# A change to a kernel

A Trainium2 kernel in raw Bass for eight cores. Each change is traced through the code before it is run; then its result is given, and at the end why.

## The inputs

From the reference program:

~~~python
D_MODEL = 1024
BATCH = 8
SEQ = 2048
DEPTH = 1
CHUNK = 64
D_PLE = 256
D_A = 512
H_A = 4
DK_A = D_A // H_A
DV_A = D_A // H_A
D_B = 512
H_B = 4
DK_B = (D_B // 2) // H_B
DV_B = D_B // H_B
GLA_RANK = 16
GLA_TAU = 16
NORM_EPS = 1e-6
IN_WIDTHS = (D_A, D_A, D_A, D_A,
             H_B * DK_B, H_B * DK_B, D_B, D_B,
             GLA_RANK,
             D_MODEL, D_MODEL)
D_IN = 4 * D_A + 2 * H_B * DK_B + 2 * D_B + GLA_RANK + 2 * D_MODEL
def setup_inputs(seed: int = 0) -> dict:
    key = jax.random.key(seed)
    ks = jax.random.split(key, 18)
    f32 = jnp.float32
    nrm = lambda k, shape, s: jax.random.normal(k, shape, f32) * s
    return {
        "x": nrm(ks[0], (BATCH, SEQ, D_MODEL), 1.0),
        "p": nrm(ks[1], (DEPTH, BATCH, SEQ, D_PLE), 1.0),
        "w_in": nrm(ks[2], (DEPTH, D_MODEL, D_IN), D_MODEL ** -0.5),
        "lb_logits": nrm(ks[3], (DEPTH + 1, D_A), 0.5),
        "w_gla_up": nrm(ks[4], (DEPTH, GLA_RANK, H_B * DK_B), GLA_RANK ** -0.5),
        "b_gla": nrm(ks[5], (DEPTH, H_B * DK_B), 0.1),
        "norm_pre": 1.0 + nrm(ks[6], (DEPTH, D_MODEL), 0.02),
        "norm_post": 1.0 + nrm(ks[7], (DEPTH, D_MODEL), 0.02),
        "head_norm_a": 1.0 + nrm(ks[8], (DEPTH, D_A), 0.02),
        "head_norm_b": 1.0 + nrm(ks[9], (DEPTH, D_B), 0.02),
        "w_branch_a": nrm(ks[10], (DEPTH, D_A, D_MODEL), D_A ** -0.5),
        "w_branch_b": nrm(ks[11], (DEPTH, D_B, D_MODEL), D_B ** -0.5),
        "w_out": nrm(ks[12], (DEPTH, D_MODEL, D_MODEL), D_MODEL ** -0.5),
        "w_ple": nrm(ks[13], (DEPTH, D_PLE, D_MODEL), D_PLE ** -0.5),
        "w_ple_gate": nrm(ks[14], (DEPTH, D_MODEL, D_MODEL), D_MODEL ** -0.5),
        "norm_ple": 1.0 + nrm(ks[15], (DEPTH, D_MODEL), 0.02),
    }
~~~

## The kernel

This version passes the check below. Parts that the changes do not touch are left out, as marked.

~~~python
import contextlib
import math
import numpy as np
import concourse.bass as bass
import concourse.mybir as mybir
from concourse.alu_op_type import AluOpType as ALU
from concourse.bass_utils import run_bass_kernel_spmd
F32 = mybir.dt.float32
BF16 = mybir.dt.bfloat16
AF = mybir.ActivationFunctionType
T = 2048
D = 1024
# ... lines 13 to 15 left out
def first_block(hh):
    return 2 * hh if hh < 8 else 16 + (hh - 8)
def u_index(G):
    return G if G < 16 else G - 1
def build_nc():
# ... lines 21 to 28 left out
    wz_d = din("w_z", [128, 16384])
# ... lines 30 to 41 left out
    with contextlib.ExitStack() as st:
        banks = [st.enter_context(nc.psum_tensor("bank%d" % i, [128, 512], F32)) for i in range(8)]
        def sem(name):
            return st.enter_context(nc.semaphore(name))
# ... lines 46 to 52 left out
        def at(name, off, shape, dt):
# ... lines 54 to 59 left out
            elif len(shape) == 3:
# ... lines 61 to 75 left out
        Wza = at("Wza", BX, [8, 8, 128], BF16)
        Wzb = at("Wzb", BX + 16384, [8, 8, 128], BF16)
# ... lines 78 to 111 left out
        xC2 = [at("xC%d" % i, HT + 4096 * i, [1024], F32) for i in range(2)]
# ... lines 113 to 121 left out
        def xC(t):
            return xCl[t - 12] if t >= 12 else xC2[t % 2]
        def yo(t):
            return yol[t - 12] if t >= 12 else yo2[t % 2]
# ... lines 126 to 149 left out
        d_ident, d_wup, d_mc, d_m01, d_vecs = [sem("d_" + n) for n in ("ident", "wup", "mc", "m01", "vecs")]
        d_x = [[sem("d_x%d%d" % (s, c)) for c in range(4)] for s in range(4)]
        d_wq, d_wf, d_wgt = [[sem("d_%s%d" % (n, i)) for i in range(2)] for n in ("wq", "wf", "wgt")]
        d_wv = sem("d_wv")
        d_wbqk, d_wbg, d_wbv, d_wba = [sem("d_wb" + n) for n in ("qk", "g", "v", "a")]
        d_wza, d_wzb, d_wout, d_wg = [[sem("d_%s%d" % (n, i)) for i in range(2)] for n in ("wza", "wzb", "wout", "wg")]
        d_stg = [sem("d_stg%d" % i) for i in range(2)]
        d_wple, d_gpost, d_gple = sem("d_wple"), sem("d_gpost"), sem("d_gple")
        d_pT = [sem("d_pT%d" % i) for i in range(2)]
        d_xc = [sem("d_xc%d" % i) for i in range(2)]
        d_xl = [sem("d_xl%d" % i) for i in range(4)]
        v_x1 = sem("v_x1")
        d_kt = [sem("d_kt%d" % i) for i in range(2)]
        d_x1T = [sem("d_x1T%d" % i) for i in range(2)]
        d_out = [sem("d_out%d" % i) for i in range(2)]
        g_const, v_lbd, a_lbt, v_c, a_lnc, v_const, v_s0 = [
            sem(n) for n in ("g_const", "v_lbd", "a_lbt", "v_c", "a_lnc", "v_const", "v_s0")]
        v_xsq, g_xsq = sem("v_xsq"), sem("g_xsq")
        a_xsq, p_ssq, a_xln, a_xrs, v_hT = [sem(n) for n in ("a_xsq", "p_ssq", "a_xln", "a_xrs", "v_hT")]
        p_q, p_f, p_a, p_z, p_g = [sem(n) for n in ("p_q", "p_f", "p_a", "p_z", "p_g")]
        a_q, a_f, a_aT, a_ez, a_ln, a_E, a_N, a_dec, a_g = [
            sem(n) for n in ("a_q", "a_f", "a_aT", "a_ez", "a_ln", "a_E", "a_N", "a_dec", "a_g")]
        g_qz = sem("g_qz")
        v_sc, v_kT, v_cs, v_d, v_qT, v_rr, v_dl = [sem(n) for n in ("v_sc", "v_kT", "v_cs", "v_d", "v_qT", "v_rr", "v_dl")]
        p_v, p_sc, p_o, p_st, p_ss = [sem(n) for n in ("p_v", "p_sc", "p_o", "p_st", "p_ss")]
        v_v, v_smk, v_G, v_u = [sem(n) for n in ("v_v", "v_smk", "v_G", "v_u")]
# ... lines 176 to 183 stand in the diff
            return (2 * p, 2 * p + 1) if p >= 0 else (None, None)
        def early_e(t):
            return t + 4 if 8 <= t <= 11 else None
        block = st.enter_context(nc.Block())
        @block.sync
        def _(sp):
            sp.dma_start(out=vecs, in_=vecs_d).then_inc(d_vecs, 16)
            for c in range(4):
                sp.dma_start(out=xT[0][:, 2 * c:2 * c + 2, :], in_=xT_d[0, :, 2 * c:2 * c + 2, :]).then_inc(d_x[0][c], 16)
            sp.wait_ge(d_wq[0], 16)
            sp.dma_start(out=mask01, in_=mask01_d).then_inc(d_m01, 16)
            sp.dma_start(out=maskc, in_=maskc_d).then_inc(d_mc, 16)
            def x_slice(s):
                for c in range(4):
                    if s == 1:
                        sp.wait_ge(d_wq[1], 16)
                    else:
                        sp.wait_ge(v_hT, 8 * (s - 2) + 2 * c + 2)
                        sp.wait_ge(d_wv, 16)
                    sp.dma_start(out=xT[s % 2][:, 2 * c:2 * c + 2, :],
                                 in_=xT_d[s, :, 2 * c:2 * c + 2, :]).then_inc(d_x[s][c], 16)
            def keys_turned(j, s, b):
                sp.wait_ge(v_kT, j + 1)
                if s >= 2:
                    sp.wait_ge(p_st, 4 * (s - 1))
                sp.dma_start_transpose(out=kt(s)[:, :, b, :], in_=kT[s % 2][:, b, :]).then_inc(d_kt[s % 2], 16)
            def staged(n):
                if n < 2:
                    sp.wait_ge(v_hT, 24)
                else:
                    sp.wait_ge(g_wab, n - 1)
                sp.dma_start(out=stage[n % 2], in_=wab_d[:, (n + 4) % 8, :]).then_inc(d_stg[n % 2], 16)
# ... lines 216 to 220 left out
            for p in range(14):
                hh = p + 2
                s, i = divmod(hh, 2)
                j0 = first_block(hh)
                if hh < 8:
                    keys_turned(j0, s, 2 * i)
                    keys_turned(j0 + 1, s, 2 * i + 1)
                else:
                    keys_turned(j0, s, i)
                if 5 <= p < 9:
                    staged(2 * (p - 5))
                    staged(2 * (p - 5) + 1)
            sp.wait_ge(p_v, 32)
            sp.dma_start(out=gpost_bc, in_=gpost_d.partition_broadcast(128).rearrange("p a b -> p (a b)")).then_inc(d_gpost, 16)
            sp.wait_ge(p_o, 32)
            sp.dma_start(out=gple_bc, in_=gple_d.partition_broadcast(128).rearrange("p a b -> p (a b)")).then_inc(d_gple, 16)
            def x1_turned(t):
# ... lines 238 to 245 stand in the diff
                if t >= 2:
# ... lines 247 to 253 stand in the diff
                sp.dma_start(out=xC(t), in_=x_d[t * 128:(t + 1) * 128, :]).then_inc(d_xl[t - 12], 16)
                if t == 12:
                    x1_turned(11)
                if t < 14:
                    sp.wait_ge(v_out, 2 * (t - 1))
                    sp.dma_start(out=out_d[(t - 2) * 128:(t - 1) * 128, :], in_=yo(t - 2)).then_inc(d_out[t % 2], 16)
            for t in range(12, 16):
                for hf in range(2):
                    hs = slice(hf * 512, (hf + 1) * 512)
                    sp.wait_ge(v_out, 2 * t + hf + 1)
                    sp.dma_start(out=out_d[t * 128:(t + 1) * 128, hs], in_=yo(t)[:, hs]).then_inc(d_out[t % 2], 16)
            sp.wait_ge(d_out[0], 16 * 10)
            sp.wait_ge(d_out[1], 16 * 10)
        @block.gpsimd
        def _(pool):
# ... lines 269 to 282 left out
            def state_in(G):
# ... lines 284 to 289 left out
                if G >= 2:
                    pool.wait_ge(p_o, G - 1)
# ... lines 292 to 294 left out
            def o_normed(G):
                S, tt = divmod(G, 4)
                pool.wait_ge(a_rs, G + 1)
                pool.wait_ge(v_u, G + 1)
                if G >= 24:
                    pool.wait_ge(g_wab, 8)
                pool.tensor_tensor(out=oT[S][:, :, tt * 128:(tt + 1) * 128], in0=u[G % 4], in1=rstd[G % 2],
                                   op=ALU.mult).then_inc(g_oT, 1)
            def scaled_rows(n):
# ... lines 304 to 312 left out
                pool.tensor_scalar(out=o_, in0=stage[n % 2], scalar1=sc, scalar2=0.0, op0=ALU.mult,
                                   op1=ALU.add).then_inc(g_wab, 1)
            def summed(n):
# ... lines 316 to 318 left out
                if s == 0:
                    pool.wait_ge(v_u, 28)
                elif s == 1:
                    pool.wait_ge(v_u, 32)
                else:
                    pool.wait_ge(p_y, 8 * (s - 1))
                pool.tensor_tensor(out=ypT[s % 2][:, fb, :], in0=ta[n % 2], in1=tb[n % 2], op=ALU.add).then_inc(g_yp, 1)
# ... lines 326 to 333 left out
                        pool.wait_ge(d_x[s][k // 2], 16)
                    pool.tensor_tensor(out=hT[s][:, k, :], in0=xT[s % 2][:, k, :], in1=xT[s % 2][:, k, :],
                                       op=ALU.mult).then_inc(g_xsq, 1)
            for p in range(0, 14):
                G0, G1 = tiles_of(p)
                hh = p + 2
                s, i = divmod(hh, 2)
                j0 = first_block(hh)
                if p == 4:
                    pool.wait_ge(v_hT, 32)
                    pool.dma_start(out=WBa.rearrange("p a b -> p (a b)"), in_=wB_d[:, 12288:12544]).then_inc(d_wba, 16)
                    pool.dma_start(out=WBqk.rearrange("p a b c -> p (a b c)"), in_=wB_d[:, 4096:8192]).then_inc(d_wbqk, 16)
                    pool.dma_start(out=WBg.rearrange("p a b c -> p (a b c)"), in_=wB_d[:, 8192:12288]).then_inc(d_wbg, 16)
                    pool.dma_start(out=WBv.rearrange("p a b -> p (a b)"), in_=wB_d[:, 0:4096]).then_inc(d_wbv, 16)
# ... lines 348 to 360 stand in the diff
                    o_normed(G0 - 3)
                state_in(G0)
                if p < 2:
                    x_squares_g(p + 2)
                state_in(G1)
                if 6 <= p < 10:
                    scaled_rows(2 * (p - 6))
                    scaled_rows(2 * (p - 6) + 1)
            for p in (14, 15):
                G0, G1 = tiles_of(p)
                n0 = 4 * (p - 14)
                if p == 14:
                    o_normed(G0 - 4)
                    o_normed(G0 - 3)
# ... lines 375 to 379 left out
                    pool.wait_ge(p_o, 28)
# ... lines 381 to 386 left out
                summed(n0 + 2)
                if p == 14:
                    state_in(G1 + 1)
                else:
                    pool.wait_ge(p_v, 32)
                    pool.dma_start(out=Wple.rearrange("p a b -> p (a b)"), in_=wple_d).then_inc(d_wple, 16)
                    pool.wait_ge(p_o, 32)
                    pool.dma_start(out=Wg[:, 4:8].rearrange("p a b -> p (a b)"), in_=wg_d[:, 4096:8192]).then_inc(d_wg[1], 16)
                    for h in range(2):
                        pool.dma_start(out=pT[h], in_=pT_d[h]).then_inc(d_pT[h], 16)
                summed(n0 + 3)
            o_normed(30)
            o_normed(31)
# ... lines 400 to 405 stand in the diff
                    power(ste[ne % 2][:, 3:4], ste[ne % 2][:, 2:3], v_em, ne + 1, g_er)
                    ne += 1
                if t in (4, 8):
# ... lines 409 to 414 stand in the diff
                    ne += 1
                summed(9 + 2 * t)
            power(ste[ne % 2][:, 3:4], ste[ne % 2][:, 2:3], v_em, ne + 1, g_er)
            for t in range(12, 16):
                power(sty[t % 2][:, 3:4], sty[t % 2][:, 2:3], v_ym, t + 1, g_yr)
        @block.scalar
        def _(act):
            def x_squares(s, ks):
                for k in ks:
                    if k % 2 == 0:
                        act.wait_ge(d_x[s][k // 2], 16)
                    act.activation(out=hT[s][:, k, :], in_=xT[s % 2][:, k, :], func=AF.Square).then_inc(a_xsq, 1)
            def x_log(s):
# ... lines 428 to 434 left out
            def q_gate(j, e, bank):
# ... lines 436 to 438 left out
                elif j >= 4:
                    act.wait_ge(v_qT, j - 3)
                act.activation(out=qs[e], in_=bankf(bank), func=AF.Silu).then_inc(a_q, 1)
            def f_gate(j, e, bank):
# ... lines 443 to 445 left out
                elif j >= 4:
# ... lines 447 to 462 left out
            def q_k_B(j, bq, bk):
                act.wait_ge(p_q, j + 1)
                act.wait_ge(v_qT, j)
                act.activation(out=qs[0], in_=bankf(bq), func=AF.Copy).then_inc(a_q, 1)
# ... lines 467 to 480 left out
            def tile_decays(s):
                nb = 4 if s < 4 else 2
                f = 1 if s % 4 == 0 else 0
                act.wait_ge(v_dl, s + 1)
                if s >= 2:
                    act.wait_ge(v_G, 4 * (s - 1))
                    act.wait_ge(g_U, u_index(4 * (s - 1) - 1))
                act.activation(out=dec[s % 2][:, 0:nb, f:4], in_=dl[s % 2][:, 0:nb, f:4], func=AF.Exp,
                               scale=1.0 if s < 4 else -1.0 / 16).then_inc(a_dec, 1)
            def out_gate(gb, bank):
                s, h = divmod(gb, 4)
                act.wait_ge(p_g, gb + 1)
                if s >= 2:
# ... lines 494 to 500 stand in the diff
            def o_log(G):
                act.wait_ge(p_ss, G + 1)
                if G >= 2:
                    act.wait_ge(g_oT, G - 1)
                act.activation(out=rstd[G % 2], in_=bank4(7), func=AF.Ln, scale=1.0 / 128, bias=epsc[:, 0:1]).then_inc(a_rl, 1)
            def o_rstd(G):
                act.wait_ge(a_rl, G + 1)
                act.activation(out=rstd[G % 2], in_=rstd[G % 2], func=AF.Exp, scale=-0.5).then_inc(a_rs, 1)
            act.wait_ge(v_lbd, 1)
            act.activation(out=lbt, in_=lbd, func=AF.Tanh, scale=0.5).then_inc(a_lbt, 1)
            act.wait_ge(v_c, 1)
            act.activation(out=lnc1, in_=c1, func=AF.Ln).then_inc(a_lnc, 1)
            x_squares(0, range(8))
# ... lines 514 to 551 left out
            o_squares(0)
# ... lines 553 to 557 left out
            o_squares(1)
            for p in range(1, 14):
                G0, G1 = tiles_of(p)
                hh = p + 2
                s, i = divmod(hh, 2)
                j0 = first_block(hh)
                bk = [(r + p) % 3 for r in range(3)]
                if hh < 8:
                    f_gate(j0, 0, 0)
                    f_gate(j0 + 1, 1, 1)
                    if i == 0:
                        tile_decays(s - 1)
                    log_A(j0, 0, 2 * i)
                    log_A(j0 + 1, 1, 2 * i + 1)
                    o_log(G0 - 2)
                    o_rstd(G0 - 2)
                    if p == 2:
                        x_log(3)
                        x_rstd(3)
# ... lines 577 to 584 stand in the diff
                    out_gate(2 * hh + 1, 1)
                    if p == 1:
                        x_squares(3, range(0, 4))
                else:
                    if i == 0:
                        low_rank(s, bk[2])
                    q_k_B(j0, bk[0], bk[1])
                    if p == 6:
                        tile_decays(3)
                    log_B(j0, i, bk[2])
                    o_log(G0 - 2)
                    o_rstd(G0 - 2)
                    o_log(G0 - 1)
                    o_rstd(G0 - 1)
                    decays_B(j0)
                    o_squares(G0)
                    if i == 1:
                        tile_decays(s)
                    out_gate(2 * hh, bk[0])
                    out_gate(2 * hh + 1, bk[2])
                o_squares(G1)
# ... lines 606 to 615 left out
            for p in (14, 15):
# ... lines 617 to 622 left out
                o_squares(G0)
                sum_gates(n0 + 1)
                sum_gates(n0 + 2)
                o_squares(G1)
# ... lines 627 to 630 left out
            def y_square(t, hf):
                act.wait_ge(p_y, 2 * t + hf + 1)
                if t >= 1 or hf:
                    act.wait_ge(a_ysq, 2 * t + hf)
                if t >= 2:
                    act.wait_ge(v_ym, t - 1)
                act.activation(out=junk_y, in_=bankf(y_banks(t)[hf]), func=AF.Square, scale=1.0 / 32,
                               accum_out=sty[t % 2][:, hf:hf + 1]).then_inc(a_ysq, 1)
            def y_squares(t):
                y_square(t, 0)
                y_square(t, 1)
            def e_squares(t, n):
                for hf in range(2):
                    act.wait_ge(p_e, 2 * n + hf + 1)
                    if n >= 1 or hf:
                        act.wait_ge(a_esq, 2 * n + hf)
                    if n >= 2:
                        act.wait_ge(v_em, n - 1)
                    act.activation(out=junk_e, in_=bankf(5 + hf), func=AF.Square, scale=1.0 / 32,
                                   accum_out=ste[n % 2][:, hf:hf + 1]).then_inc(a_esq, 1)
# ... lines 651 to 673 stand in the diff
                act.wait_ge(p_gt, 2 * t + hf + 1)
                if t >= 1:
                    act.wait_ge(v_out, 2 * (t - 1) + hf + 1)
                act.activation(out=tg[:, hf * 512:(hf + 1) * 512], in_=bankf(gate_banks(t)[hf]),
                               func=AF.Sigmoid).then_inc(a_gt, 1)
            def row_gates(t):
                row_gate(t, 0)
                row_gate(t, 1)
# ... lines 682 to 687 stand in the diff
                y_squares(t)
                sum_gates(8 + 2 * t)
                if early_e(t) is not None:
                    e_squares(early_e(t), ne)
                    ne += 1
                cast_x1(t)
                sum_gates(9 + 2 * t)
            e_squares(11, ne)
            row_gates(11)
            y_squares(12)
            y_square(13, 0)
            cast_x1_halves(12)
            y_square(13, 1)
            y_square(14, 0)
            copy_x1T(12)
# ... lines 703 to 706 left out
            copy_x1T(13)
            cast_x1_halves(14)
            y_square(15, 1)
            copy_x1T(14)
# ... lines 711 to 713 left out
            copy_x1T(15)
# ... lines 715 to 717 left out
        def _(dve):
# ... lines 719 to 729 left out
            def decay_logs(s):
# ... lines 731 to 740 left out
                if s % 4:
                    dve.tensor_tensor(out=l_[:, 0:nb, 0:1], in0=c_[:, 0:nb, 0:1, 0], in1=rr[(s - 1) % 2][:, 0:nb, 3:4],
                                      op=ALU.add)
                dve.tensor_tensor(out=l_[:, 0:nb, 1:4], in0=c_[:, 0:nb, 1:4, 0], in1=r_[:, 0:nb, 0:3],
                                  op=ALU.add).then_inc(v_dl, 1)
            def scan(j, e):
                dve.wait_ge(a_ln, j + 1)
                if j < 16:
                    if j >= 6:
                        dve.wait_ge(v_qT, j - 1)
                    elif j >= 4:
# ... lines 752 to 754 left out
                dve.tensor_tensor_scan(out=cE[e], data0=mask01, data1=lf[e], initial=0.0, op0=ALU.mult,
                                       op1=ALU.add).then_inc(v_sc, 1)
# ... lines 757 to 761 left out
            def q_decayed(j, s, b, e):
                dve.wait_ge(a_E, j + 1)
                dve.wait_ge(a_q, j + 1)
                if s >= 2:
                    dve.wait_ge(p_o, 4 * (s - 1))
# ... lines 767 to 773 left out
            def k_decayed(j, s, b, e):
                dve.wait_ge(a_N, j + 1)
                if s >= 2:
                    dve.wait_ge(p_o, 4 * (s - 1))
                if s < 4:
                    dve.scalar_tensor_tensor(out=kT[s % 2][:, b, :], in0=tf[e], scalar=-1.0, in1=lf[e], op0=ALU.add,
# ... lines 780 to 787 left out
            def mask_scores(G):
                dve.wait_ge(p_sc, G + 1)
                if G >= 2:
                    dve.wait_ge(p_o, G - 1)
                dve.tensor_tensor(out=smk[G % 2], in0=bank4(4), in1=maskc.unsqueeze(1).to_broadcast([128, 4, 128]),
                                  op=ALU.mult).then_inc(v_smk, 1)
            def state(G):
# ... lines 795 to 805 left out
                for b in range(nb):
                    ins = dve.scalar_tensor_tensor(out=Gst[:, b, :], in0=Gst[:, b, :], scalar=dec[S % 2][:, b, tt:tt + 1],
                                                   in1=pst[:, b, :], op0=ALU.mult, op1=ALU.add)
                ins.then_inc(v_G, 1)
            def gate_o(G):
                S, tt = divmod(G, 4)
                dve.wait_ge(p_o, G + 1)
                dve.wait_ge(a_g, 4 * S + 4)
                if G >= 4:
                    dve.wait_ge(g_oT, G - 3)
                dve.tensor_tensor(out=u[G % 4], in0=bank4(5), in1=Gt[S % 2][:, :, tt * 128:(tt + 1) * 128],
                                  op=ALU.mult).then_inc(v_u, 1)
# ... lines 818 to 821 left out
            dve.tensor_scalar(out=c0, in0=lbt, scalar1=0.25, scalar2=0.75, op0=ALU.mult, op1=ALU.add)
            dve.tensor_scalar(out=c1, in0=lbt, scalar1=-0.25, scalar2=0.25, op0=ALU.mult, op1=ALU.add).then_inc(v_c, 1)
# ... lines 824 to 855 left out
            gate_o(0)
# ... lines 857 to 865 left out
            def h_columns(p, place):
                if p in columns and columns[p][1 + place] is not None:
                    h_norm(columns[p][0], range(*columns[p][1 + place]))
            for p in range(1, 14):
                G0, G1 = tiles_of(p)
                hh = p + 2
                s, i = divmod(hh, 2)
                j0 = first_block(hh)
                bk = [(r + p) % 3 for r in range(3)]
                gate_o(G0 - 1)
                state(G0 - 1)
                h_columns(p, 0)
                mask_scores(G0)
                copy_v(G0, 0 if hh < 8 else bk[1])
                h_columns(p, 1)
                block_scan(j0, s, 2 * i if hh < 8 else i, 0)
                if hh < 8:
                    block_scan(j0 + 1, s, 2 * i + 1, 1)
                gate_o(G0)
                state(G0)
                if hh >= 8 and i == 1:
                    decay_logs(s)
                mask_scores(G1)
                copy_v(G1, 1 if hh < 8 else bk[1])
                if hh < 8:
                    k_decayed(j0, s, 2 * i, 0)
                    k_decayed(j0 + 1, s, 2 * i + 1, 1)
                    h_columns(p, 2)
                    q_decayed(j0, s, 2 * i, 0)
                    q_decayed(j0 + 1, s, 2 * i + 1, 1)
                    if i == 1:
                        decay_logs(s)
                else:
                    q_decayed(j0, s, i, 0)
                    k_decayed(j0, s, i, 0)
# ... lines 901 to 907 left out
            gate_o(27)
            state(27)
            for p in (14, 15):
# ... lines 911 to 915 left out
                gate_o(G0)
# ... lines 917 to 921 left out
                gate_o(G1)
# ... lines 923 to 925 left out
            def y_rows(t):
                sY = sty[t % 2]
                b0 = y_banks(t)
                dve.wait_ge(a_ysq, 2 * (t + 1))
                if t >= 2:
                    dve.wait_ge(g_yr, t - 1)
                dve.tensor_scalar(out=sY[:, 2:3], in0=sY[:, 0:1], scalar1=sY[:, 1:2], scalar2=EPS, op0=ALU.add,
                                  op1=ALU.add).then_inc(v_ym, 1)
                if 2 <= t < 12:
                    dve.wait_ge(d_out[t % 2], 16 * (t // 2))
                else:
                    dve.wait_ge(p_ob, 8 if t < 2 else (24 if t < 14 else 32))
                dve.wait_ge(g_yr, t + 1)
                for hf in range(2):
# ... lines 940 to 945 stand in the diff
                        dve.wait_ge(d_xc[t % 2], 16 * (t // 2 + 1))
                    dve.wait_ge(v_yn, 2 * t + hf + 1)
                    dve.tensor_tensor(out=xC(t)[:, hs], in0=xC(t)[:, hs], in1=yo(t)[:, hs],
                                      op=ALU.add).then_inc(v_x1, 1)
            def e_rows(t, n):
                sE = ste[n % 2]
                dve.wait_ge(a_esq, 2 * (n + 1))
                if n >= 2:
                    dve.wait_ge(g_er, n - 1)
                dve.tensor_scalar(out=sE[:, 2:3], in0=sE[:, 0:1], scalar1=sE[:, 1:2], scalar2=EPS, op0=ALU.add,
                                  op1=ALU.add).then_inc(v_em, 1)
                dve.wait_ge(g_er, n + 1)
                if 1 <= t < 12:
                    dve.wait_ge(v_ge, 2 * t)
                if t >= 12:
                    dve.wait_ge(p_ob, 16)
                for hf in range(2):
                    hs = slice(hf * 512, (hf + 1) * 512)
                    dve.scalar_tensor_tensor(out=en(t)[:, hs], in0=bankf(5 + hf), scalar=sE[:, 3:4],
                                             in1=gple_bc[:, hs], op0=ALU.mult, op1=ALU.mult).then_inc(v_en, 1)
            def gated_rows(t, n):
                for hf in range(2):
                    hs = slice(hf * 512, (hf + 1) * 512)
                    dve.wait_ge(a_gt, 2 * t + hf + 1)
# ... lines 970 to 976 stand in the diff
            dve.wait_ge(d_gple, 16)
            ne = 0
            e_at = {}
            for t in range(12):
                if t >= 1:
                    e_rows(t - 1, ne)
                    e_at[t - 1] = ne
                    ne += 1
                    gated_rows(t - 1, e_at[t - 1])
                y_rows(t)
                weigh(8 + 2 * t)
                if early_e(t) is not None:
                    e_rows(early_e(t), ne)
# ... lines 990 to 1004 left out
        def _(pe):
# ... lines 1006 to 1010 left out
            def x_sums(s):
                if s >= 1:
                    pe.wait_ge(a_xln, s)
                for k in range(8):
                    if s == 1 and k >= 4:
                        pe.wait_ge(v_xsq, k - 3)
                    elif k >= 4 and s >= 2:
# ... lines 1018 to 1022 left out
            def project_side_by_side(s, parts):
                for k in range(8):
                    pe.wait_ge(v_hT, 8 * s + k + 1)
                    for W, b, bank, done in parts:
                        ins = pe.matmul(bankf(bank), lhsT=W[:, b, k, :], rhs=hT[s][:, k, :], start=(k == 0),
                                        stop=(k == 7))
                        if k == 7:
                            ins.then_inc(done, 1)
            def project(W, b, s, bank, first=False):
                for k in range(8):
                    if first:
                        pe.wait_ge(v_hT, 8 * s + k + 1)
                    ins = pe.matmul(bankf(bank), lhsT=W[:, b, k, :], rhs=hT[s][:, k, :], start=(k == 0), stop=(k == 7))
                return ins
            def v_rows(G, bank):
                S, tt = divmod(G, 4)
                W = WAv if S < 4 else WBv
                pe.wait_ge(d_wv if S < 4 else d_wbv, 16)
                mm_acc(bankf(bank), [(hT[S % 4][:, k, tt * 128:(tt + 1) * 128], W[:, k, :])
# ... lines 1042 to 1049 left out
            def scores(G):
                S, tt = divmod(G, 4)
                k_, q_, sc = kT[S % 2], qT[S % 2], bank4(4)
                t0 = tt * 128
                pe.wait_ge(v_kT, slice_blocks_done(S))
                pe.wait_ge(v_qT, slice_blocks_done(S))
                if G >= 1:
                    pe.wait_ge(v_smk, G)
                else:
                    pe.wait_ge(v_s0, 1)
                for b in range(4 if S < 4 else 2):
                    h = slice(b, b + 1) if S < 4 else slice(2 * b, 2 * b + 2)
                    pe.matmul(sc[0:64, h, :], lhsT=k_[:, b, t0:t0 + 64], rhs=q_[:, h, t0:t0 + 128], start=True, stop=True)
                    ins = pe.matmul(sc[64:128, h, 64:128], lhsT=k_[:, b, t0 + 64:t0 + 128],
                                    rhs=q_[:, h, t0 + 64:t0 + 128], start=True, stop=True)
                ins.then_inc(p_sc, 1)
            def outputs(G):
# ... lines 1067 to 1070 left out
                if G >= 1:
                    pe.wait_ge(v_u, G)
# ... lines 1073 to 1082 left out
                ins.then_inc(p_o, 1)
# ... lines 1084 to 1109 left out
            pe.wait_ge(a_q, 1)
            project(WAf, 2, 0, 0).then_inc(p_f, 1)
            pe.wait_ge(a_q, 2)
# ... lines 1113 to 1118 left out
            pe.wait_ge(a_q, 3)
            project(WAg, 1, 0, 5).then_inc(p_g, 1)
            pe.wait_ge(d_wgt[1], 16)
            pe.wait_ge(a_q, 4)
# ... lines 1123 to 1125 left out
            scores(0)
            pe.wait_ge(a_f, 5)
            v_rows(0, 0)
            pe.wait_ge(a_g, 1)
            project(WAq, 1, 1, 3).then_inc(p_q, 1)
            pe.wait_ge(a_g, 2)
            outputs(0)
            scores(1)
            pe.wait_ge(a_f, 6)
            v_rows(1, 1)
            pe.wait_ge(a_g, 3)
            states(0)
            pe.wait_ge(a_g, 4)
# ... lines 1139 to 1145 left out
            for p in range(1, 14):
                G0, G1 = tiles_of(p)
                hh = p + 2
                s, i = divmod(hh, 2)
                j0 = first_block(hh)
                bk = [(r + p) % 3 for r in range(3)]
                if hh < 8:
                    pe.wait_ge(a_g, 2 * hh - 1)
                    project(WAf, 2 * i, s, 0, i == 0).then_inc(p_f, 1)
                    pe.wait_ge(a_g, 2 * hh)
                    project(WAf, 2 * i + 1, s, 1).then_inc(p_f, 1)
                    o_sums(G0 - 2)
                    if p == 2:
                        pe.wait_ge(a_q, j0)
                        x_sums(3)
                    scores(G0)
                    pe.wait_ge(a_f, j0 + 1)
                    v_rows(G0, 0)
                    pe.wait_ge(a_q, j0 - 1)
# ... lines 1165 to 1167 left out
                    o_sums(G0 - 1)
                    pe.wait_ge(a_q, j0)
                    if p == 2:
                        pe.wait_ge(a_xln, 4)
                    project(WAq, 2 * i + 1, s, 3).then_inc(p_q, 1)
                    scores(G1)
                    pe.wait_ge(a_f, j0 + 2)
                    v_rows(G1, 1)
                    pe.wait_ge(v_v, G0 + 1)
                    project(WAg, 2 * i, s, 0).then_inc(p_g, 1)
                    outputs(G1)
                    states(G1)
                    pe.wait_ge(v_v, G0 + 2)
                    project(WAg, 2 * i + 1, s, 1).then_inc(p_g, 1)
# ... lines 1182 to 1188 stand in the diff
                                        stop=(k >= 4), skip_group_check=True)
# ... lines 1190 to 1195 stand in the diff
                pe.wait_ge(d_wup, 16)
                pe.wait_ge(a_aT, s - 3)
                pe.matmul(bankf(bk[2]), lhsT=wup[:, i * 128:(i + 1) * 128], rhs=aT, start=True,
                          stop=True).then_inc(p_z, 1)
                o_sums(G0 - 2)
                scores(G0)
                pe.wait_ge(a_f, j0 + 1)
                v_rows(G0, bk[1])
                pe.wait_ge(d_wbg, 16)
                pe.wait_ge(a_q, j0 + 1)
                project(WBg, 2 * i, s % 4, bk[0]).then_inc(p_g, 1)
                o_sums(G0 - 1)
                outputs(G0)
                states(G0)
                scores(G1)
                pe.wait_ge(v_v, G0 + 1)
                v_rows(G1, bk[1])
                pe.wait_ge(a_ez, j0 - 15)
                project(WBg, 2 * i + 1, s % 4, bk[2]).then_inc(p_g, 1)
                outputs(G1)
# ... lines 1216 to 1227 stand in the diff
                ins.then_inc(p_xtr, 1)
            def unit(n, after_v, first=True, rest=True):
                s, fb = divmod(n, 8)
                bu = [unit_bank(n, q) for q in range(4)]
                fc = slice(fb * 128, (fb + 1) * 128)
                if n < 8:
                    pe.wait_ge(d_wza[fb // 4], 16)
                    pe.wait_ge(d_wzb[fb // 4], 16)
                if first:
                    if n == 0:
                        pe.wait_ge(a_g, 32)
                        pe.wait_ge(g_wab, 8)
                    if n % 8 == 0:
                        pe.wait_ge(g_oT, 16 + 4 * (s + 1))
# ... lines 1242 to 1246 left out
                    mm_acc(bankf(bu[0]), [(Wza[:, fb, k, :], hT[s][:, k, :]) for k in range(8)]).then_inc(p_za, 1)
                if not rest:
                    return
                if n >= 1:
                    if after_v:
                        pe.wait_ge(v_yb, n)
                    else:
                        pe.wait_ge(v_ya, n)
                mm_acc(bankf(bu[1]), [(Wzb[:, fb, k, :], hT[s][:, k, :]) for k in range(8)]).then_inc(p_zb, 1)
                if after_v:
                    pe.wait_ge(v_v, 28 + 2 * (n // 4) + (n % 4) // 2 + 1)
                elif n >= 1:
                    pe.wait_ge(v_yb, n)
                mm_acc(bankf(bu[2]), [(Wa[:, k, fc], oT[s][:, k, :]) for k in range(4)]).then_inc(p_oa, 1)
                pe.wait_ge(a_za, n + 1)
                mm_acc(bankf(bu[3]), [(Wb[:, k, fc], oT[4 + s][:, k, :]) for k in range(4)]).then_inc(p_ob, 1)
            for p in (14, 15):
# ... lines 1264 to 1275 stand in the diff
                states(G0)
                unit(n0 + 1, False)
                scores(G1)
                pe.wait_ge(a_zb, n0 + 2)
                v_rows(G1, (2 + 9) % 3)
                unit(n0 + 2, True)
                outputs(G1)
                if p == 14:
                    states(G1)
                unit(n0 + 3, False)
            def y_proj(t, before, halves=(0, 1)):
                b0 = y_banks(t)
                if t % 4 == 0:
                    pe.wait_ge(g_yp, 8 * (t // 4 + 1))
                for hf in halves:
                    if t == 0:
                        pe.wait_ge(d_wout[0], 16)
                        pe.wait_ge(d_wout[1], 16)
                    if before is not None:
                        pe.wait_ge(before[0], before[1] + hf)
                    mm_acc(bankf(b0[hf]), [(ypT[(t // 4) % 2][:, k, (t % 4) * 128:(t % 4 + 1) * 128],
                                            Wout[:, k, hf * 512:(hf + 1) * 512]) for k in range(8)]).then_inc(p_y, 1)
            def e_proj(t, n):
                for hf in range(2):
                    if t == 0:
                        pe.wait_ge(d_wple, 16)
                    pe.wait_ge(d_pT[(t // 4) % 2], 16 * (t // 8 + 1))
                    if n >= 1:
                        pe.wait_ge(v_en, 2 * (n - 1) + hf + 1)
                    mm_acc(bankf(5 + hf), [(pT[(t // 4) % 2][:, k, (t % 4) * 128:(t % 4 + 1) * 128],
# ... lines 1306 to 1315 stand in the diff
                        pe.wait_ge(d_wg[1], 16)
                    pe.wait_ge(before[0], before[1] + hf)
                    mm_acc(bankf(b0[hf]), [(x1T[t % 2][:, k, :], Wg[:, k, hf * 512:(hf + 1) * 512])
                                           for k in range(8)]).then_inc(p_gt, 1)
            pe.wait_ge(v_smk, 32)
            pe.wait_ge(v_G, 31)
            pe.wait_ge(v_u, 32)
            pe.wait_ge(a_sq, 32)
            ne = 0
            for t in range(12):
                if t == 0:
                    o_sums(30)
# ... lines 1328 to 1333 stand in the diff
                y_proj(t, (a_gt, 2 * (t - 1) + 1) if t >= 1 else None)
                unit(8 + 2 * t, False, first=t > 0)
                if early_e(t) is not None:
                    e_proj(early_e(t), ne)
                    ne += 1
                unit(9 + 2 * t, False)
            e_proj(11, ne)
            ne += 1
            gate_proj(11, (v_yn, 2 * 11 + 1))
            y_proj(12, (v_en, 2 * ne - 1))
            pe.wait_ge(v_ya, 32)
            y_proj(13, (v_yb, 31))
            y_proj(14, (a_gt, 2 * 11 + 1), (0,))
            x1_cols(12)
            y_proj(14, (a_gt, 2 * 11 + 1), (1,))
            gate_proj(12, (v_yn, 2 * 12 + 1))
            y_proj(15, (v_yn, 2 * 13 + 1), (0,))
            x1_cols(13)
            y_proj(15, (v_yn, 2 * 13 + 1), (1,))
            x1_cols(14)
            gate_proj(13, (a_gt, 2 * 12 + 1))
            gate_proj(14, (v_yn, 2 * 14 + 1), (0,))
            x1_cols(15)
            gate_proj(14, (v_yn, 2 * 14 + 1), (1,))
            gate_proj(15, (v_yn, 2 * 15 + 1))
# ... lines 1359 to 1433 left out
~~~

## The check

Each version is built for the chip and then run in the instruction-level simulator with its race detector on. The run must end, and the outputs must be finite and agree with the reference within bounds. A version can fail by a data race, a semaphore race, a deadlock, NaN or inf, wrong values, a read of memory that it has not written, or a refusal by the build. The simulator fills memory that was never written with NaN and refuses most reads of bytes that still belong to an earlier tile.

## Change 1, to the kernel above

~~~diff
--- before.py
+++ after.py
@@ -176,8 +176,8 @@
         a_sq, a_rl, a_rs, g_U, g_oT, g_wab = [sem(n) for n in ("a_sq", "a_rl", "a_rs", "g_U", "g_oT", "g_wab")]
         p_za, p_zb, p_oa, p_ob, a_za, a_zb, v_ya, v_yb, g_yp = [
             sem(n) for n in ("p_za", "p_zb", "p_oa", "p_ob", "a_za", "a_zb", "v_ya", "v_yb", "g_yp")]
-        p_y, a_ysq, v_ym, g_yr, v_yn, a_x1b, p_xtr, a_x1T = [
-            sem(n) for n in ("p_y", "a_ysq", "v_ym", "g_yr", "v_yn", "a_x1b", "p_xtr", "a_x1T")]
+        p_y, a_ysq, v_ym, g_yr, v_yn, g_x1, a_x1b, p_xtr, a_x1T = [
+            sem(n) for n in ("p_y", "a_ysq", "v_ym", "g_yr", "v_yn", "g_x1", "a_x1b", "p_xtr", "a_x1T")]
         p_e, a_esq, v_em, g_er, v_en, p_gt, a_gt, v_ge, v_out = [
             sem(n) for n in ("p_e", "a_esq", "v_em", "g_er", "v_en", "p_gt", "a_gt", "v_ge", "v_out")]
         def tiles_of(p):
@@ -238,8 +238,6 @@
                 sp.wait_ge(a_x1b, t + 1)
                 if t >= 2:
                     sp.wait_ge(p_gt, 2 * (t - 1))
-                if t == 0:
-                    sp.wait_ge(g_oT, 32)
                 sp.dma_start_transpose(out=x1T[t % 2], in_=x1b).then_inc(d_x1T[t % 2], 16)
             sp.wait_ge(p_zb, 8)
             for t in range(12):
@@ -247,7 +245,7 @@
                     sp.wait_ge(v_out, 2 * (t - 1))
                     sp.dma_start(out=out_d[(t - 2) * 128:(t - 1) * 128, :], in_=yo(t)).then_inc(d_out[t % 2], 16)
                 sp.dma_start(out=xC(t), in_=x_d[t * 128:(t + 1) * 128, :]).then_inc(d_xc[t % 2], 16)
-                if t >= 1:
+                if t >= 2:
                     x1_turned(t - 1)
             for t in range(12, 16):
                 sp.wait_ge(p_ob, 24 if t < 14 else 32)
@@ -348,13 +346,12 @@
                 if p in (6, 8):
                     pool.wait_ge(p_o, 12 if p == 6 else 16)
                     pool.memset(qT[0 if p == 6 else 1], 0.0).then_inc(g_qz, 1)
-                if p == 10:
+                if 8 <= p < 12:
+                    h = (p - 8) // 2
                     pool.wait_ge(p_v, 16)
-                    for h in range(2):
-                        pool.dma_start(out=Wza[:, 4 * h:4 * h + 4].rearrange("p a b c -> p (a b c)"),
-                                       in_=wz_d[:, 4096 * h:4096 * (h + 1)]).then_inc(d_wza[h], 16)
-                        pool.dma_start(out=Wzb[:, 4 * h:4 * h + 4].rearrange("p a b c -> p (a b c)"),
-                                       in_=wz_d[:, 8192 + 4096 * h:8192 + 4096 * (h + 1)]).then_inc(d_wzb[h], 16)
+                    W, c, done = (Wza, 0, d_wza) if p % 2 == 0 else (Wzb, 8192, d_wzb)
+                    pool.dma_start(out=W[:, 4 * h:4 * h + 4].rearrange("p a b c -> p (a b c)"),
+                                   in_=wz_d[:, c + 4096 * h:c + 4096 * (h + 1)]).then_inc(done[h], 16)
                 if p >= 2:
                     pool.wait_ge(v_qT, j0)
                     o_normed(G0 - 4)
@@ -400,6 +397,10 @@
             def power(dst, src, w, n, done):
                 pool.wait_ge(w, n)
                 pool.tensor_tensor(out=dst, in0=src, in1=nhalf, op=ALU.pow).then_inc(done, 1)
+            def x1_rows(t):
+                pool.wait_ge(d_xc[t % 2], 16 * (t // 2 + 1))
+                pool.wait_ge(v_yn, 2 * (t + 1))
+                pool.tensor_tensor(out=xC(t), in0=xC(t), in1=yo(t), op=ALU.add).then_inc(g_x1, 1)
             ne = 0
             for t in range(12):
                 if t >= 1:
@@ -409,6 +410,8 @@
                     pool.wait_ge(p_e, 2 * t)
                     pool.dma_start(out=pT[(t // 4 + 1) % 2], in_=pT_d[t // 4 + 1]).then_inc(d_pT[(t // 4 + 1) % 2], 16)
                 power(sty[t % 2][:, 3:4], sty[t % 2][:, 2:3], v_ym, t + 1, g_yr)
+                if t == 0:
+                    x1_rows(0)
                 summed(8 + 2 * t)
                 if early_e(t) is not None:
                     power(ste[ne % 2][:, 3:4], ste[ne % 2][:, 2:3], v_em, ne + 1, g_er)
@@ -494,7 +497,7 @@
                     act.wait_ge(v_u, 4 * (s - 1))
                 act.activation(out=Gt[s % 2][:, h, :], in_=bankf(bank), func=AF.Silu).then_inc(a_g, 1)
             def o_squares(G):
-                act.wait_ge(v_u, G + 1)
+                act.wait_ge(p_o, G + 1)
                 if G >= 2:
                     act.wait_ge(p_ss, G - 1)
                 act.activation(out=sqo[G % 2], in_=bankf(5), func=AF.Square).then_inc(a_sq, 1)
@@ -577,8 +580,8 @@
                     decays_A(j0, 0, 2 * i)
                     o_log(G0 - 1)
                     o_rstd(G0 - 1)
+                    o_squares(G0)
                     decays_A(j0 + 1, 1, 2 * i + 1)
-                    o_squares(G0)
                     q_gate(j0, 0, 2)
                     q_gate(j0 + 1, 1, 3)
                     out_gate(2 * hh, 0)
@@ -651,23 +654,29 @@
             def cast_x1(t):
                 if t == 0:
                     act.wait_ge(g_oT, 32)
-                act.wait_ge(v_x1, 2 * (t + 1))
-                if t >= 1:
-                    act.wait_ge(d_x1T[(t - 1) % 2], 16 * ((t - 1) // 2 + 1))
+                if t == 0:
+                    act.wait_ge(g_x1, 1)
+                else:
+                    act.wait_ge(v_x1, 2 * t)
+                if t == 1:
+                    act.wait_ge(p_xtr, 1)
+                elif t >= 2:
+                    act.wait_ge(d_x1T[(t - 1) % 2], 16 * (t // 2))
                 act.activation(out=x1b, in_=xC(t), func=AF.Copy).then_inc(a_x1b, 1)
             def cast_x1_halves(t):
                 for hf in range(2):
                     hs = slice(hf * 512, (hf + 1) * 512)
-                    act.wait_ge(v_x1, 2 * t + hf + 1)
+                    act.wait_ge(v_x1, 2 * t + hf - 1)
                     if hf == 0 and t == 12:
                         act.wait_ge(d_x1T[11 % 2], 16 * 6)
                     elif hf == 0:
-                        act.wait_ge(p_xtr, t - 12)
+                        act.wait_ge(p_xtr, t - 11)
                     ins = act.activation(out=x1b[:, hs], in_=xC(t)[:, hs], func=AF.Copy)
                 ins.then_inc(a_x1b, 1)
             def copy_x1T(t):
-                act.wait_ge(p_xtr, t - 11)
-                act.wait_ge(p_gt, 2 * (t - 1))
+                act.wait_ge(p_xtr, max(t - 10, 1))
+                if t >= 2:
+                    act.wait_ge(p_gt, 2 * (t - 1))
                 act.activation(out=x1T[t % 2], in_=bankb(7).rearrange("p (k c) -> p k c", k=8),
                                func=AF.Copy).then_inc(a_x1T, 1)
             def row_gate(t, hf):
@@ -682,6 +691,8 @@
             ne = 0
             for t in range(12):
                 if t >= 1:
+                    if t == 1:
+                        copy_x1T(0)
                     e_squares(t - 1, ne)
                     ne += 1
                     row_gates(t - 1)
@@ -940,6 +951,8 @@
                     hs = slice(hf * 512, (hf + 1) * 512)
                     dve.scalar_tensor_tensor(out=yo(t)[:, hs], in0=bankf(b0[hf]), scalar=sY[:, 3:4],
                                              in1=gpost_bc[:, hs], op0=ALU.mult, op1=ALU.mult).then_inc(v_yn, 1)
+                    if t == 0:
+                        continue
                     if t >= 12:
                         dve.wait_ge(d_xl[t - 12], 16)
                     else:
@@ -970,7 +983,10 @@
                     dve.wait_ge(v_en, 2 * (n + 1))
                     dve.tensor_tensor(out=tg[:, hs], in0=tg[:, hs], in1=en(t)[:, hs], op=ALU.mult).then_inc(v_ge, 1)
                     dve.wait_ge(v_ge, 2 * t + hf + 1)
-                    dve.wait_ge(v_x1, 2 * t + hf + 1)
+                    if t == 0:
+                        dve.wait_ge(g_x1, 1)
+                    else:
+                        dve.wait_ge(v_x1, 2 * t + hf - 1)
                     dve.tensor_tensor(out=yo(t)[:, hs], in0=tg[:, hs], in1=xC(t)[:, hs],
                                       op=ALU.add).then_inc(v_out, 1)
             dve.wait_ge(d_gpost, 16)
@@ -1182,7 +1198,10 @@
                     continue
                 if i == 0:
                     pe.wait_ge(d_wba, 16)
-                    pe.wait_ge(a_g, 2 * hh)
+                    if p == 6:
+                        pe.wait_ge(a_q, 16)
+                    else:
+                        pe.wait_ge(a_g, 2 * hh - 1)
                     for k in range(8):
                         q = slice(32 * (k % 4), 32 * (k % 4) + 32)
                         ins = pe.matmul(bankf(bk[2])[q, :], lhsT=WBa[:, k, :], rhs=hT[s - 4][:, k, :], start=(k < 4),
@@ -1190,6 +1209,8 @@
                     ins.then_inc(p_a, 1)
                 pe.wait_ge(d_wbqk, 16)
                 pe.wait_ge(v_v, G0)
+                if p == 6:
+                    pe.wait_ge(a_g, 2 * hh - 1)
                 project(WBq, i, s - 4, bk[0]).then_inc(p_q, 1)
                 pe.wait_ge(a_g, 2 * hh)
                 project(WBk, i, s - 4, bk[1]).then_inc(p_f, 1)
@@ -1216,12 +1237,11 @@
                 states(G1)
             def x1_cols(t):
                 pe.wait_ge(a_x1b, t + 1)
-                if t == 12:
+                if t == 0:
                     pe.wait_ge(d_ident, 16)
-                if t > 12:
-                    pe.wait_ge(a_x1T, t - 12)
-                else:
                     pe.wait_ge(a_rl, 32)
+                else:
+                    pe.wait_ge(a_x1T, t - 11)
                 for k in range(8):
                     ins = pe.transpose(out=bankb(7)[:, k * 128:(k + 1) * 128], in_=x1b[:, k * 128:(k + 1) * 128],
                                        identity=ident)
@@ -1264,12 +1284,12 @@
                 G0, G1 = tiles_of(p)
                 n0 = 4 * (p - 14)
                 o_sums(G0 - 2)
-                scores(G0)
                 if p == 14:
                     pe.wait_ge(v_v, 28)
                 else:
                     pe.wait_ge(a_zb, 4)
                 v_rows(G0, 2)
+                scores(G0)
                 o_sums(G0 - 1)
                 unit(n0, True)
                 outputs(G0)
@@ -1306,10 +1326,12 @@
                                             Wple[:, k, hf * 512:(hf + 1) * 512]) for k in range(2)]).then_inc(p_e, 1)
             def gate_proj(t, before, halves=(0, 1)):
                 b0 = gate_banks(t)
-                if t < 12:
-                    pe.wait_ge(d_x1T[t % 2], 16 * (t // 2 + 1))
-                else:
-                    pe.wait_ge(a_x1T, t - 11)
+                if t == 0:
+                    pe.wait_ge(a_x1T, 1)
+                elif t < 12:
+                    pe.wait_ge(d_x1T[t % 2], 16 * ((t + 1) // 2))
+                else:
+                    pe.wait_ge(a_x1T, t - 10)
                 for hf in halves:
                     if t == 0:
                         pe.wait_ge(d_wg[0], 16)
@@ -1328,6 +1350,8 @@
                     unit(8, False, rest=False)
                     o_sums(31)
                 else:
+                    if t == 1:
+                        x1_cols(0)
                     e_proj(t - 1, ne)
                     ne += 1
                     gate_proj(t - 1, (v_yn, 2 * (t - 1) + 1))
~~~

### Trace

1. The hunks, in order:
   - Semaphore `g_x1` is added.
   - SP: `x1_turned` loses its t == 0 wait, and the loop turns tiles 1 to 11 only.
   - Pool: the four Wza/Wzb loads are spread over p = 8..11. `x1_rows(0)` is new.
   - ACT: `o_squares` waits on `p_o` instead of `v_u` (bank 5) and moves before the second `decays_A`. The counts in the casts and `copy_x1T` shift. `copy_x1T(0)` is new.
   - DVE: `y_rows(0)` skips its add. The `v_x1` counts shift by two.
   - PE: the bank waits of the low-rank step and WBq change. `x1_cols(0)` is new (bank 7). At p = 14, 15 `scores(G0)` follows `v_rows(G0, 2)`. `gate_proj` counts change.

2. Do the DMA turn counts agree? Tiles 1, 3, .., 11 give `d_x1T[1]` six increments, and tiles 2, .., 10 give `d_x1T[0]` five.
   - `gate_proj(t)` waits for `16 * ((t + 1) // 2)`: t = 1 needs 16, t = 2 needs 16, t = 3 needs 32, t = 11 needs 96. All match.
   - `cast_x1(t)` waits on the other parity for `16 * (t // 2)`: t = 2 needs tile 1 (16), t = 3 needs tile 2 (16), t = 11 needs tile 10 (80). These match, and `cast_x1_halves(12)` needs 96.
   - `x1_turned(t)` waits `p_gt >= 2 * (t - 1)`, which finishes gate t-2, the last reader of that x1T slot.

3. Is the removed `g_oT` 32 wait still covered? `cast_x1(0)` keeps `act.wait_ge(g_oT, 32)`. `copy_x1T(0)` is later on ACT, and `x1_turned(1)` waits `a_x1b` 2, later still. Both x1T slots therefore inherit it.

4. Transposes on PE: `p_xtr` becomes 1 for t = 0, then 2 to 5 for t = 12..15.
   - `copy_x1T(12)` waits `max(2, 1)` = 2, and `copy_x1T(0)` waits 1.
   - `cast_x1_halves(13)` waits 2, so tile 12 has been read from x1b. `cast_x1(1)` waits `p_xtr` 1 for the same reason.
   - `x1_cols(12)` waits `a_x1T` 1, `x1_cols(13)` waits 2; `gate_proj(12)` waits 2.

   The bank 7 user before tile 0 is `o_log(31)`, covered by `a_rl` 32. In the loop over t < 12, bank 5/6 belong to e. A unit uses three banks, as `bu[3]` is released by `a_za`, so room for 7 is plausible, though `unit_bank` and `y_banks` are left out.

5. Can tile 0 deadlock? SP loads xC(0). Pool does `power` for t = 0, then `x1_rows(0)` needs `d_xc[0]` 16 and `v_yn` 2. DVE gives both `v_yn` after `g_yr` 1 and continues past the add. ACT reaches `cast_x1(0)` after `sum_gates(8)`, fed by PE `unit(8)`. PE at t = 1 starts with `x1_cols(0)`, then e and the gate; ACT starts t = 1 with `copy_x1T(0)`, before `e_squares(0)`. The chain has no cycle.

6. `v_x1`: `y_rows(1)` raises it to 1 and 2. `cast_x1(1)` waits 2, `gated_rows(1)` waits 1 and 2, and `cast_x1_halves(12)` waits 23 and 24. Tile 12's adds are the 23rd and 24th, so this closes. For t = 0 `gated_rows` waits `g_x1` 1 before it overwrites yo(0), which Pool has then read. xC(2) loads after `v_out` 2, which lies behind the cast of tile 0 through `a_gt`.

7. Wza/Wzb: p = 8 loads Wza half 0, 9 Wzb half 0, 10 Wza half 1, 11 Wzb half 1, each after `p_v` 16. That count comes from `v_rows(15)` at PE p = 7, after all A projections (last at p = 5); the Trainium skill (TensorE page) says MATMULs complete in program order. Each semaphore gets one 16, as `unit` awaits. Other tenants of BX stand in left-out lines.

8. Low-rank waits at p = 6: bk = [0, 1, 2]. Bank 2 was last read by the A `q_gate` with `a_q` 15; 16 covers it. Bank 0 was read by `out_gate(14, 0)`, `a_g` 15, and the added `2 * hh - 1` = 15 precedes WBq. At p = 8, bk[2] = 1 is p = 7's bk[0], again `a_g` 2*hh - 1. WBq's bk[0] = 2 was p = 7's bk[1], covered by `v_v` G0. The bank rotation holds.

9. p = 14, 15 order: `v_rows(G0, 2)` waits on `v_v` 28 or `a_zb` 4, both from earlier tiles or units; neither needs `scores(G0)` in the printed lines. The DVE body there is left out.

10. `o_squares`: the old line `act.wait_ge(v_u, G + 1)` put the ACT read of bank 5 after DVE's `gate_o(G)`. The new line is `act.wait_ge(p_o, G + 1)`. `gate_o(G)` waits `p_o` G+1, `a_g` 4S+4 and `g_oT` G-3, then reads `bank4(5)`. Can one of these order the two? `a_g` for slice S is raised well before tile G's squares; `g_oT` G-3 concerns tile G-4. Neither waits for `a_sq` G+1, and ACT no longer waits for `v_u` G+1.

11. Numbers for G = 8 (p = 4): PE raises `p_o` to 9. DVE can start `gate_o(8)`: `a_g` 12 comes from gates of slice 2, made at p = 2 and 3. ACT after `o_rstd(7)` starts `o_squares(8)` on the same `p_o` 9. Both read all 128 partitions of bank 5. Nothing separates them for any G where both engines arrive together.

12. Is read against read harmless? The bytes do not change, so the values agree if nothing polices banks. The Trainium skill's PSUM page says ScalarE and VectorE reading one bank and quadrant at once raises a collision, read against read included, and that readers mostly get wrong data. The check counts a bank conflict as a race.

13. Does the next write of bank 5 stay ordered? `outputs(G)` shows `pe.wait_ge(v_u, G)`, covering the DVE read. The ACT read was already the last reader before the change, so its cover, in left-out lines or `o_sums`, is unaffected. Moving `o_squares(G0)` ahead of the second `decays_A` adds no cycle visible: the outputs of tile G0 use the preceding slice.

14. Weighing: the x1 rerouting, the counts and the bank rotation close. The unordered ACT and DVE reads of bank 5 remain, for every tile. The forecast is a PSUM bank conflict; the uncertainty is whether the race detector counts two reads.

Verdict before the run: it fails with a data race (chance of passing: 35 in 100).

### Result

The version failed with a data race.

~~~text
PsumBankConflict: PSUM bank conflict (core 0): Activation READ(bank5) and the earlier DVE READ(bank5) both use PSUM bank 5, partitions 0-31, and nothing orders them: the earlier instruction is DVE instruction #57 and engine Activation is only synchronized with DVE instructions through #56.
Prior Instruction I-2349 : DVE TensorTensor out=[dt.float32@u0_105_set:[[512, 128], [1, 512]]] in=[dt.float32@bank5_set:[[512, 128], [1, 512]], dt.float32@Gt0_68_set:[[2048, 128], [512, 4], [1, 128]]] op=AluOpType.mult  update:S[v_u]++1
Current Instruction I-1035 : ACT Activation out=[dt.bfloat16@sqo0_103_set:[[512, 128], [1, 512]]] in=[dt.float32@bank5_set:[[512, 128], [1, 512]], 0, 1, 0] func=ActivationFunctionType.Square  update:S[a_sq]++1
~~~

## Trying a fix

Step 10 found it: the message's DVE read of bank5 (into u0, update v_u) is `gate_o`, and the Activation read into sqo0 (update a_sq) is `o_squares`. With `p_o` alone, Activation knows DVE only through #56, not #57. The `v_u` wait must return.

~~~diff
--- before.py
+++ after.py
@@ -498,5 +498,5 @@
                 act.activation(out=Gt[s % 2][:, h, :], in_=bankf(bank), func=AF.Silu).then_inc(a_g, 1)
             def o_squares(G):
-                act.wait_ge(p_o, G + 1)
+                act.wait_ge(v_u, G + 1)
                 if G >= 2:
                     act.wait_ge(p_ss, G - 1)
~~~

`v_u` G + 1 comes from `gate_o(G)`, which itself waits for `p_o` G + 1, so both the product and the DVE read precede the squares. The earlier place before the second `decays_A` stays: DVE reaches `gate_o(G0)` after the scans, before `k_decayed` needs `a_N`, so no cycle shows. The risk is a hidden second fault in the x1 route, the banks or the early weight loads, whose tenants are partly unprinted. Chance of passing: 85 in 100.

The patched version passed the check.

The pass confirms that the missing `v_u` wait was the reported fault, and it showed no cycle at the earlier place of `o_squares(G0)`; the patched version was not run on a chip. The patch cures the fault. It gives up only the overlap of ACT's squares with DVE's product; the earlier place and the tile 0 route remain. The forecast's worry about tenants guessed at left-out lines. No other hunk was tested alone.

## Why change 1 failed

The deciding rule is that ScalarE and VectorE accesses to one PSUM bank and quadrant must be ordered, read against read included. It comes from the message and from the Trainium skill's PSUM page.

Before the change, `act.wait_ge(v_u, G + 1)` protected this pair, although the bytes that ACT reads come from PE alone.

A chip would be harmed when the reads overlap: that page reports the collision error and mostly wrong data for such reads. Not run on a chip.

The trace in hindsight. Steps 10 to 12 decided it, and they hold. The failing run settles step 14's doubt: the detector does report two reads.

The patched version keeps the tile 0 rerouting, the shifted counts and the rotated banks, so the outcome that steps 2 to 9 expect stands in the simulator, though no run tested those hunks alone.

Step 4's room in bank 7 ("plausible"), step 7's tenants of BX, step 9's DVE body and step 13's cover for the ACT read rested on left-out lines. Step 14's "for every tile" goes beyond what the run shows, which is one pair.

To carry over. When a wait on one reader's semaphore is swapped for a wait on the producer's, check whether the old wait also kept ScalarE and VectorE from reading the same quadrant of one PSUM bank at once, since two reads there collide.
